# A change to a kernel

A Trainium2 kernel in raw Bass. Each change is traced through the code before it is run; then its result is given, and at the end why.

## The inputs

From the reference program:

~~~python
D_MODEL = 1024
BATCH = 1
SEQ = 1024
DEPTH = 1
CHUNK = 64
N_MEM = 256
EPS = 1e-6
GDN_HEADS = 4
GDN_DK = 128
GDN_DV = 128
CONV_K = 4
DSA_HEADS = 8
DSA_HD = 64
IDX_HEADS = 16
IDX_HD = 64
TOPK_MAX = 256
XA_HEADS = 4
XA_HD = 128
D_FF = ((8 * D_MODEL + 3 * 256 - 1) // (3 * 256)) * 256
GDN_KEY_DIM = GDN_HEADS * GDN_DK
GDN_VAL_DIM = GDN_HEADS * GDN_DV
GDN_CONV_CH = 2 * GDN_KEY_DIM + GDN_VAL_DIM
DSA_DIM = DSA_HEADS * DSA_HD
IDX_Q_DIM = IDX_HEADS * IDX_HD
IN_SPLITS = (GDN_CONV_CH, GDN_VAL_DIM, GDN_HEADS, GDN_HEADS,
             DSA_DIM, DSA_DIM, DSA_DIM, IDX_Q_DIM, IDX_HD, IDX_HEADS)
D_IN = GDN_CONV_CH + GDN_VAL_DIM + 2 * GDN_HEADS + 3 * DSA_DIM + IDX_Q_DIM + IDX_HD + IDX_HEADS
D_MIX = GDN_VAL_DIM + DSA_DIM
XA_DIM = XA_HEADS * XA_HD
kernel_name = "hybrid_gdn_dsa_memxattn_block"
_drawn_inputs = setup_inputs
def setup_inputs(seed: int = 0) -> dict:
    key = jax.random.key(seed)
    ks = jax.random.split(key, 24)
    f32 = jnp.float32
    def dense(k, fan_in, fan_out):
        return jax.random.normal(k, (DEPTH, fan_in, fan_out), f32) * fan_in ** -0.5
    def gain(k, n):
        return 1.0 + 0.02 * jax.random.normal(k, (DEPTH, n), f32)
    x = jax.random.normal(ks[0], (BATCH, SEQ, D_MODEL), f32)
    mem = jax.random.normal(ks[1], (BATCH, N_MEM, D_MODEL), f32)
    dt = jnp.exp(jax.random.uniform(ks[6], (DEPTH, GDN_HEADS), f32, np.log(1e-3), np.log(1e-1)))
    return {
        "x": x,
        "mem": mem,
        "g_mix": gain(ks[2], D_MODEL),
        "w_in": dense(ks[3], D_MODEL, D_IN),
        "conv_w": jax.random.normal(ks[4], (DEPTH, CONV_K, GDN_CONV_CH), f32) * CONV_K ** -0.5,
        "a_log": jnp.log(jax.random.uniform(ks[5], (DEPTH, GDN_HEADS), f32, 1.0, 16.0)),
        "dt_bias": dt + jnp.log(-jnp.expm1(-dt)),
        "g_gdn_out": gain(ks[7], GDN_DV),
        "g_q_dsa": gain(ks[8], DSA_HD),
        "g_k_dsa": gain(ks[9], DSA_HD),
        "w_out": dense(ks[10], D_MIX, D_MODEL),
        "g_xattn": gain(ks[11], D_MODEL),
        "g_mem": gain(ks[12], D_MODEL),
        "w_xq": dense(ks[13], D_MODEL, XA_DIM),
        "w_xkv": dense(ks[14], D_MODEL, 2 * XA_DIM),
        "g_xq": gain(ks[15], XA_HD),
        "g_xk": gain(ks[16], XA_HD),
        "w_xo": dense(ks[17], XA_DIM, D_MODEL),
        "g_ffn": gain(ks[18], D_MODEL),
        "w_gu": dense(ks[19], D_MODEL, 2 * D_FF),
        "w_down": dense(ks[20], D_FF, D_MODEL),
    }
def setup_inputs(seed=0):
    import zlib
    import numpy as np
    out = dict(_drawn_inputs(seed))
    spreads = {}
    factors = {'g_gdn_out': 6.555,
     'g_q_dsa': 8.0,
     'g_k_dsa': 8.0,
     'g_xattn': 8.0,
     'g_mem': 8.0,
     'g_xq': 8.0,
     'g_xk': 8.0,
     'g_ffn': 4.264}
    for name, (base, spread) in spreads.items():
        noise = np.random.default_rng([zlib.crc32(name.encode()), seed]).standard_normal(out[name].shape)
        drawn = base * np.exp(spread * noise) if base else spread * noise
        out[name] = __import__('jax').numpy.asarray(drawn.astype(out[name].dtype))
    for name, factor in factors.items():
        out[name] = (out[name] * factor).astype(out[name].dtype)
    return out
~~~

## The kernel

This version passes the check below. Parts that the changes do not touch are left out, as marked.

~~~python
from contextlib import ExitStack
import concourse.bass as bass
from concourse import mybir
F32 = mybir.dt.float32
F32R = mybir.dt.float32r
ALU = mybir.AluOpType
ACT = mybir.ActivationFunctionType
AX = mybir.AxisListType.X
P = 128
SEQ, D, N_MEM = 1024, 1024, 256
CHUNK = 64
KT = D // P
TT = SEQ // P
BANK = 512
# ... lines 15 to 40 left out
    def mark(self, ins, name, rnd=0):
        self.n += 1
        assert self.n == self.value(name, rnd), (name, rnd, self.n)
        ins.then_inc(self.sem, 1)
        return ins
    def wait(self, eng, name, rnd=0):
        eng.wait_ge(self.sem, self.value(name, rnd))
def chunks(n):
    return [(c, min(BANK, n - c)) for c in range(0, n, BANK)]
def build_layer(nc, x, mem, g_mix, w_in, conv_w, a_log, dt_bias, g_gdn_out, g_q_dsa, g_k_dsa, w_out,
                g_xattn, g_mem, w_xq, w_xkv, g_xq, g_xk, w_xo, g_ffn, w_gu, w_down, out):
    ctx = ExitStack()
    with ctx:
# ... lines 54 to 58 left out
        def steps(name, names):
            return Steps(sem(name), names)
# ... lines 61 to 72 left out
        Us = small("Us", CHUNK)
        Ms = small("Ms", CHUNK)
        I64 = small("I64", CHUNK)
# ... lines 76 to 107 left out
        X = at("X", [P, TT, D], 120)
# ... lines 109 to 126 left out
        QKm = at("QKm", [P, 2, BANK], 92)
        nkbd = at("nkbd", [P, 8 * P], 96)
        Tm = at("Tm", [P, BANK], 100)
        Xm = at("Xm", [P, BANK], 102)
# ... lines 131 to 134 left out
        S = at("S", [P, 2, BANK], 116)
# ... lines 136 to 155 left out
        gM = at("gM", [P, D], 202)
# ... lines 157 to 226 left out
        class Norm:
            def __init__(self, tag, X, n, dst, ready, flip=0, last=None):
                self.X, self.n, self.dst, self.ready, self.flip = X, n, dst, ready, flip
# ... lines 230 to 238 left out
        def norm_act(act, m, after=None):
# ... lines 240 to 243 left out
            for t in range(m.n):
# ... lines 245 to 247 left out
                act.activation(junk[:, t % 2, :], m.X[:, t, :], ACT.Square,
# ... lines 249 to 257 left out
        def norm_dve_lo(dve, m, t):
            for j in range(2):
                dve.wait_ge(m.hi, 2 * t + j + 1)
                dve.tensor_tensor(dst_of(m, 1, t, j), blocks(m.bank(t, j)),
                                  dst_of(m, 0, t, j).bitcast(F32), ALU.subtract).then_inc(m.lo, 1)
        def norm_pool_tile(pool, m, t, g_count):
# ... lines 264 to 268 left out
            link("p", pool, p_chain, pool.tensor_tensor(xn[:, t % 2, :], m.X[:, t, :], gB[:, :], ALU.mult))
            pool.wait_ge(m.rs, t + 1)
            pool.wait_ge(m.xn, t)
            pool.tensor_tensor(xn[:, t % 2, :], xn[:, t % 2, :], bc(rs[:, t:t + 1], [P, D]), ALU.mult).then_inc(m.xn, 1)
        def norm_dve_tile(dve, m, t, g_count):
            dve.wait_ge(m.sd, t + 1)
            dve.reciprocal(rs[:, t:t + 1], sd[:, t:t + 1]).then_inc(m.rs, 1)
            if m.last == m.n or t not in POOL_TILES:
# ... lines 277 to 283 left out
                dve.scalar_tensor_tensor(xn[:, t % 2, :], m.X[:, t, :], rs[:, t:t + 1], gB[:, :],
                                         ALU.mult, ALU.mult).then_inc(m.xn, 1)
# ... lines 286 to 322 left out
        def down_pe(pe, slots, split, blk, lhs, ready, after=None, third=None):
            for r in range(4):
                for s in range(2):
                    if r == 0:
                        pe.wait_ge(w_split, split - 1 + s)
                    if r % 2 == 0:
                        ready(s, r // 2)
                    for q in range(4):
                        t, h = (4 * r + q) // 2, q % 2
                        if third and (r, s, q) == (0, 0, 2):
                            third()
                        if s == 0 and (r or blk is not None):
                            pe.wait_ge(down_add, (0 if blk is None else blk) + 4 * r + q - 3)
                        whi, wlo = (WS[:, slots[s], a, h * BANK:(h + 1) * BANK] for a in (0, 1))
                        xhi, xlo = lhs(s, t)
                        acc = ps[:, 4 + q, :]
                        pe.matmul(acc, xlo, whi, start=(s == 0), stop=False)
                        pe.matmul(acc, xhi, wlo, start=False, stop=False)
                        mm = pe.matmul(acc, xhi, whi, start=False, stop=(s == 1))
                        if s == 1:
                            mm.then_inc(down_out, 1)
                        elif (r, q) == (3, 3):
                            mm.then_inc(first_done, 1)
                if after:
                    after(r)
        def down_dve(dve, blk, first=False, after=None):
            for o in range(16):
                t, h = o // 2, o % 2
                dve.wait_ge(down_out, blk + o + 1)
                if first:
                    dve.wait_ge(x_in[t // 2], 32)
                else:
                    dve.wait_ge(down_add, blk + o - 15)
                xs = X[:, t, h * BANK:(h + 1) * BANK]
                dve.tensor_tensor(xs, xs, ps[:, 4 + o % 4, :], ALU.add).then_inc(down_add, 1)
                if after and h:
                    after(t)
        small_ev = sem("small_evac")
        wba_tr, wba_ev = sem("wba_tr"), sem("wba_ev")
        qi_hi = sem("qi_hi")
        qi_lo = sem("qi_lo")
        dots_out, relu_out, acc_out = sem("dots_out"), sem("relu_out"), sem("score_acc")
        entries = [(a, j, t, c, w) for a in range(8) for j in range(2) for t in range(TT) if (t + 1) * P > TOPK
                   for c, w in chunks((t + 1) * P)]
        PER_A = len(entries) // 8
        PER_J = PER_A // 2
        conv_ev, silu_ev = sem("conv"), sem("silu")
        spilled = [sem("spilled0"), sem("spilled1")]
        topk = sem("topk")
        cols_ev = sem("cols_tr")
        cols_sb = sem("cols_sb")
        norm1 = Norm("n1", X, TT, HS, lambda e, t: e.wait_ge(x_in[t // 2], 16))
        nm_ss, nm_sd, nm_rs, nm_xn, nm_tr, nm_ev = (sem("nm_" + x) for x in ("ss", "sd", "rs", "xn", "tr", "ev"))
        kw_in = [sem("kw_in0"), sem("kw_in1")]
        kv_done, kv_ev = sem("kv_done"), sem("kv_evac")
        gM_in, kv_out, kv_in = sem("gM_in"), sem("kv_stored"), sem("kv_in")
        m_in = sem("mem_in")
        norm2 = Norm("n2", X, TT, HS, lambda e, t: e.wait_ge(down_add, 16 * 3 + 2 * t + 2),
                     last=TT - 2)
        norm3 = Norm("n3", X, TT, HS, lambda e, t: e.wait_ge(down_add, 16 * 5 + 2 * t + 2), last=TT - 2)
        LV = range(1, 6)
        g0p = steps("g0_pe", ["sums"] + [f"st{u}" for u in range(8)] + [f"bc{e}" for e in range(16)])
        g0a = steps("g0_act", ["beta", "abs", "exp", "ln", "ea"] + [f"sq{u}" for u in range(8)]
                    + ["sd", "ed", "erem", "last"])
        g0d = steps("g0_dve", ["z", "max", "sp", "g", "rs", "nbed"] + [f"n{e}" for e in range(16)])
        gp = steps("gdn_pe", ["k0", "k1", "v0", "v1", "GQ", "diff", "db0", "db1", "x0"]
                   + [f"{x}{s}" for s in LV for x in (("y", "zt", "z") if s < 5 else ("y", "zt"))] + ["w0", "w1"])
# ... lines 390 to 396 stand in the diff
        T_ON = 6
        td = steps("gpost_dve", ["r0"] + [f"on0{h}" for h in range(2)] + ["r1"] + [f"on1{h}" for h in range(2)]
                   + [f"y{i}" for i in range(TT)])
        ta = steps("gpost_act", [f"q{t}" for t in range(T_ON)] + ["sd0"] + [f"q{t}" for t in range(T_ON, TT)] + ["sd1"])
        z_in = sem("z_in")
        qk_in = [sem(f"qk_in{i}") for i in range(3)]
        d0p = steps("d0_pe", [f"st{e}" for e in range(16)] + [f"bc{e}" for e in range(16)])
        d0a = steps("d0_act", [f"sq{e}" for e in range(16)] + ["sd"])
        d0d = steps("d0_dve", ["rs"] + [f"n{e}" for e in range(16)])
        v_tr, v_ev = sem("v_tr"), sem("v_ev")
        lg, Lw, ex, rcp, nrm = (sem("dsa_" + x) for x in ("lg", "L", "exp", "r", "norm"))
        ptr, pta, ptd, pvd, dyb = (sem("dsa_" + x) for x in ("ptr", "pt_act", "pt_dve", "pv", "y"))
        duos = [(t, a) for q in range(TT // 2) for a in range(SH // 2) for t in (q, TT - 1 - q)]
        pt0 = [0]
        for t, a in duos:
            pt0.append(pt0[-1] + 2 * len(chunks((t + 1) * P)))
        def pt_banks(i):
            t = duos[i][0]
            per = chunks((t + 1) * P)
            return [(pt0[i] + hp * len(per) + k, hp, c, w) for hp in range(2) for k, (c, w) in enumerate(per)]
        def pt_bank(m):
            return (4, 5, 7)[m % 3]
        def pt_free(eng, m):
            if m % 2 == 0:
                eng.wait_ge(pta, m // 2 + 1)
            else:
                eng.wait_ge(ptd, m // 2 + 1)
        def xt_bank(j):
            return 4 if j < 7 else 0
        def xv_bank(j):
            return 6 if j < 7 else 2
        hs_hi, hs_lo = sem("hs_hi"), sem("hs_lo")
        YS = [(10, None), (11, 12), (13, 14), (0, 1), (2, 3), (4, 5), (6, 7), (8, 9)]
        def y_part(k, part):
            i = YS[k][part]
            return y0lo[:, :] if i is None else HS[:, i // KT, i % KT, :]
        xkp = steps("xk_pe", ["stat", "v0", "v1", "bc0", "bc1"])
        xka = steps("xk_act", ["sq", "sd", "v0", "v1"])
        xkd = steps("xk_dve", ["rs", "n0", "n1"])
        xu_done, xu_ev, xsq, xst, xsd, xrs = (sem("xq_" + x) for x in ("half", "evac", "sq", "sums", "sd", "rs"))
        xlg, x_max, xmx, xex, xr, xpn, xptr, xpte = (sem("xa_" + x) for x in (
            "lg", "rawmax", "max", "exp", "r", "pn", "ptr", "pt"))
        xov = sem("xa_ov")
        xo_, xohi, xolo = sem("xa_o"), sem("xa_ohi"), sem("xa_olo")
        f_sil, f_prod, f_hi, f_lo = sem("ff_silu"), sem("ff_prod"), sem("ff_hi"), sem("ff_lo")
        f_half = sem("ff_half")
        out_sem = sem("out_stored")
        def bc(ap, shape):
            return ap.to_broadcast(shape)
        PREP = ["in", "gq", "mask", "decay", "x0"] + [f"{x}{s}" for s in LV for x in "yz"] + ["w"]
        def half_unit(e):
            u, half = e // 2, e % 2
            return u, (kD if u < 4 else qD)[:, u % 4, half * BANK:(half + 1) * BANK], half
        DSA_PARTS = {0: ("top", 0, 0), 1: ("top", 0, 0), 2: ("on", 0, 0), 3: ("sq", 0, 8), 4: ("sq", 8, 16),
                     5: ("sd", 0, 0), 6: ("bc", 0, 8), 7: ("bc", 8, 16)}
        def gdn_order(prep, dsa, new_v=None, from_state=None, to_state=None, out=None):
            def run(step, c):
                if step:
                    step(c)
            for part in PREP:
                prep(0, part)
            for c in range(SEQ // CHUNK):
                run(new_v, c)
                if c < 12:
                    b, parts = c // 4 + 1, PREP[4 * (c % 4):4 * (c % 4) + 4]
                    prep(b, parts[0])
                    run(to_state, c)
# ... lines 464 to 477 left out
        def _(sp):
            def load(n, view=None, split_at=None):
# ... lines 480 to 486 left out
                elif N_OUT <= n < N_KV or n >= N_XO:
# ... lines 488 to 497 left out
            sp.dma_start(gM[:, :], g_mem[0:1, :].to_broadcast([P, D])).then_inc(gM_in, 16)
            for i in range(4):
                sp.dma_start(X[:, 2 * i:2 * i + 2, :], xv[:, 2 * i:2 * i + 2, :]).then_inc(x_in[i], 16)
# ... lines 501 to 529 left out
            gp.wait(sp, "w1", 3)
# ... lines 531 to 536 left out
            for i in (2, 3):
                sp.dma_start(X[:, 2 * i:2 * i + 2, :], xv[:, 2 * i:2 * i + 2, :]).then_inc(x_in[i], 16)
            sp.wait_ge(pvd, len(duos))
            for i in (0, 1):
                sp.dma_start(X[:, 2 * i:2 * i + 2, :], xv[:, 2 * i:2 * i + 2, :]).then_inc(x_in[i], 16)
# ... lines 542 to 560 left out
            for t in range(TT):
                sp.wait_ge(down_add, 16 * (PAIRS_FF + FFG - 1) + 2 * t + 2)
                sp.dma_start(out[0, t * P:(t + 1) * P, :], X[:, t, :]).then_inc(out_sem, 16)
            sp.wait_ge(out_sem, 16 * TT)
        @block.gpsimd
        def _(pool):
# ... lines 567 to 576 left out
            pool.memset(onesw[:, :], 0.0)
            pool.memset(blkw[:, :], 0.0)
            pool.memset(half_ones[:, :], 0.0)
            pool.memset(Lev[:, :], 0.0)
            pool.memset(Mblk[:, :], 1.0)
            step(pool.memset(Ublk[:, :], 1.0))
            pool.drain().then_inc(consts, 1)
            def split(n_split, slot, land, free, cols):
                pool.wait_ge(landed[slot], land)
                if free is not None:
                    pool.wait_ge(free[0], free[1])
                hi, lo, w = WS[:, slot, 0, 0:cols], WS[:, slot, 1, 0:cols], WR[:, slot, 0:cols]
                pool.tensor_tensor(hi, w, bc(zero1[:, 0:1], [P, cols]), ALU.add).then_inc(w_hi, 1)
                pool.wait_ge(w_hi, n_split + 1)
                pool.tensor_tensor(lo, w, hi.bitcast(F32), ALU.subtract).then_inc(w_split, 1)
            def split_of(n):
                free = None
                if n >= RING:
                    kind, count = freed[n - RING]
                    free = {"up": (unit_done, count), "first": (first_done, count), "pair": (down_out, 16 * count)}[kind]
                split(n, n % RING, landed_at[n], free, KT * N_SMALL if n == 0 else 1024)
            for n in range(RING):
                split_of(n)
            select(Ublk[:, :], [[1, P]], 0, -1)
            step(pool.memset(Ublk[0:CHUNK, CHUNK:P], 0.0))
            select(Mblk[:, :], [[-1, P]], -1, 1)
            step(pool.memset(Mblk[CHUNK:P, 0:CHUNK], 0.0))
            step(pool.memset(onesw[:, 31:32], 1.0))
            pool.memset(half_ones[0:CHUNK, 0:P], 1.0)
            pool.memset(half_ones[CHUNK:P, P:2 * P], 1.0)
            pool.memset(blkw[0:CHUNK, 30:31], 1.0)
            pool.memset(blkw[CHUNK:P, 31:32], 1.0)
            for r in (0, CHUNK):
                rows = slice(r, r + CHUNK)
                for dst, src in ((Us, Ublk), (Ms, Mblk), (I64, ident)):
                    pool.tensor_copy(dst[rows, :], src[rows, r:r + CHUNK])
                for s in range(6):
                    w = 1 << s
                    lev = Lev[rows, s * CHUNK:(s + 1) * CHUNK].rearrange("p (b c) -> p b c", c=2 * w)[:, :, 0:w]
                    nb = CHUNK // (2 * w)
                    step(pool.memset(lev, 1.0))
                    select(lev, [[-2 * w, nb], [0, w]], -w, 1)
                    select(lev, [[2 * w, nb], [0, w]], 2 * w - 1, -1)
            step(pool.iota(negdist[:, :], pattern=[[-1, SEQ]], base=SEQ - P, channel_multiplier=1,
                           allow_small_or_imprecise_dtypes=True))
            pool.drain().then_inc(consts, 1)
            for n in range(RING, N_OUT + RING):
                split_of(n)
            def v8(ap):
                return ap.rearrange("p (u c) -> p u c", c=CHUNK)
            def mask_of(m):
                return bc(m.unsqueeze(1), [P, 8, CHUNK])
            def prep(b, part):
                B = b % 2
                if part == "in":
                    if b:
                        gp.wait(pool, "w1", b - 1)
                    else:
                        g0d.wait(pool, "g")
                        g0a.wait(pool, "beta")
                    for dst, by, m, name in ((gMU[:, 0, :], gdec, Ms, "gM"), (gMU[:, 1, :], gdec, Us, "gU"),
                                             (Xm[:, :], beta, Ms, "bM")):
                        if b == 0 and name == "gM":
                            pool.wait_ge(met, 3 * MEET_MIX)
                        gl.mark(pool.tensor_tensor(v8(dst), bc(by[:, 8 * b:8 * b + 8].unsqueeze(2), [P, 8, CHUNK]),
                                                   mask_of(m[:, :]), ALU.mult), name, b)
                elif part == "mask":
# ... lines 644 to 655 stand in the diff
                        return
                    if s <= 2:
                        gd.wait(pool, "qd1", b)
                    else:
# ... lines 660 to 665 stand in the diff
                last = lastb[:, :].rearrange("p (a k) -> p a k", a=2)[:, :, 2 * (c + 1):2 * (c + 1) + 2]
                sd_.wait(pool, "S", c)
                sl_.mark(pool.tensor_tensor(Sl[:, :].rearrange("p (a l c) -> p a l c", a=2, l=2),
                                            S[:, (c + 1) % 2, :].rearrange("p (a l c) -> p a l c", a=2, l=2),
                                            bc(last.unsqueeze(3), [P, 2, 2, P]), ALU.mult), "Sl", c)
            gdn_order(prep, lambda part, e0, e1: None, to_state=decayed)
            for i, (t, a) in enumerate(duos):
                for hp in range(2):
                    j = 2 * i + hp
                    pool.wait_ge(rcp, j + 1)
                    p = L[:, i % 3, hp, 0:(t + 1) * P]
                    pool.tensor_tensor(p, p, bc(sm8[:, 16 + j % 8:17 + j % 8], [P, (t + 1) * P]), ALU.mult).then_inc(nrm, 1)
            for n in range(N_OUT + RING, N_FF):
                split_of(n)
                if n == N_KV:
                    for t in POOL_TILES:
                        norm_pool_tile(pool, norm2, t, 2)
            def ff_round(g, first=False):
                for j in range(PER):
                    slot = (N_FF + j) % RING
                    if j == 0:
                        pool.wait_ge(down_out, g * 16 + 16 * (PAIRS_FF - 1))
                        free = (f_half, g * 8 + 1)
                    elif j == 1:
                        free = (first_done, g + PAIRS_FF)
                    elif j == 2:
                        free = (down_out, g * 16 + 16 * PAIRS_FF)
                    else:
                        free = (f_half, g * 8 + (2 * (j - RING + 1) + 1))
                    split(g * PER + (N_FF + j), slot, g * 32 + (have[slot] + 16 * (1 + j // RING)), free, 1024)
                    if first and j == 0:
                        for t in POOL_TILES:
                            norm_pool_tile(pool, norm3, t, 3)
            ff_round(0, first=True)
            with pool.Fori(1, FFG) as g:
                ff_round(g)
        def tap(u, k):
            return cols_t[:, k * 12 + u:k * 12 + u + 1]
        gO, gK, gXQ, gXK, gXKQ = (cols_t[:, c:c + 1] for c in (48, 50, 54, 52, 55))
        def wcol(c0, n):
            return wba[:, :].rearrange("p (t c) -> p t c", c=24)[:, :, c0:c0 + n]
        def by_head(t, c0=0):
            return t[:, c0:c0 + 32].rearrange("p (c l) -> p c l", l=2)
        def both(src, hl):
            return QKV[:, src + 2 * hl:src + 2 * hl + 2, :].rearrange("p a t -> p (a t)")
        def unit_of(u, c0=0, c1=SEQ // CHUNK):
            return both(u // 4 * 4, u % 2).rearrange("p (c a k) -> p a c k", a=2, k=CHUNK)[:, u % 4 // 2, c0:c1, :]
        def by_chunks(ap):
            return ap.rearrange("p (c k) -> p c k", k=CHUNK)
        def pairs_of(c):
            for hl in range(2):
                for hh in range(2):
                    yield 2 * (c % 4) + hl, hl, hh, slice(CHUNK * hh, CHUNK * hh + CHUNK)
        @block.tensor
        def _(pe):
            pe.wait_ge(consts, 1)
            for t in range(2):
                pe.wait_ge(nm_xn, t + 1)
                for j in range(2):
                    for k in range(4):
                        mm = pe.transpose(ps[:, 4 + 2 * t + j, k * P:(k + 1) * P],
                                          xn[:, t, (4 * j + k) * P:(4 * j + k + 1) * P], ident[:, :])
                    mm.then_inc(nm_tr, 1)
            for a in range(8):
                norm_pe_tile(pe, norm1, a)
                pe.wait_ge(nm_ev, 4)
                pe.wait_ge(kw_in[a % 2], 16 * (a // 2 + 1))
# ... lines 733 to 814 left out
                    for e in range(4 * (v - 12), 4 * (v - 12) + 4):
                        u, half = e // 2, e % 2
                        if e >= 4:
                            g0d.wait(pe, f"n{e - 4}")
                        g, j = 2 * (u % 2) + half, u // 2
                        mm = pe.matmul(ps[:, 4 + e % 4, :], bc(pick(g, j), [32, P]), rsT[32 * g:32 * g + 32, :],
                                       start=True, stop=True)
                        g0p.mark(mm, f"bc{e}")
            meet(0, pe)
            def per_unit(b, fn):
                for ul in range(8):
                    for par in range(2):
                        r = slice(CHUNK * par, CHUNK * par + CHUNK)
                        mm = fn(ul, par, r)
                return mm
            def prep(b, part):
                B = b % 2
                if part == "in":
                    if b:
                        gd.wait(pe, "TT5", b - 1)
                        ga.wait(pe, "w1", b - 1)
                    for src, b0 in ((4, 0), (8, 2)):
                        for j in range(2):
                            for q in range(4):
                                c, hl = 4 * b + 2 * j + q // 2, q % 2
                                mm = pe.transpose(ps[:, b0 + j, q * P:(q + 1) * P], both(src, hl)[:, c * P:(c + 1) * P],
                                                  ident[:, :])
                            gp.mark(mm, ("k" if src == 4 else "v") + str(j), b)
                elif part == "gq":
                    gd.wait(pe, "kd1", b)
                    def gq(bank, src):
                        def fn(ul, par, r):
                            c0 = (4 * b + ul // 2) * P + par * CHUNK
                            c = slice(c0, c0 + CHUNK)
                            return pe.matmul(ps[r, bank, ul * CHUNK:(ul + 1) * CHUNK], both(4, ul % 2)[:, c],
                                             both(src, ul % 2)[:, c], start=True, stop=True)
                        return fn
                    per_unit(b, gq(0, 4))
                    gp.mark(per_unit(b, gq(1, 0)), "GQ", b)
                    gd.wait(pe, "vb1", b)
                    gl.wait(pe, "gU", b)
                    pe.matmul(ps[:, 2, :], Ublk[:, :], gMU[:, 0, :], start=True, stop=True)
                    gp.mark(pe.matmul(ps[:, 3, :], Mblk[:, :], gMU[:, 1, :], start=True, stop=True), "diff", b)
                elif part == "decay":
                    ga.wait(pe, "gQ", b)
                    for j in range(2):
                        for q in range(4):
                            col = 8 * b + 4 * j + q
                            mm = pe.matmul(ps[:, 2 + j, q * P:(q + 1) * P], bc(gdec[:, col:col + 1], [P, P]),
                                           Ublk[:, :], start=True, stop=True)
                        gp.mark(mm, f"db{j}", b)
                elif part == "x0":
                    gl.wait(pe, "X0", b)
                    gp.mark(per_unit(b, lambda ul, par, r: pe.matmul(
                        ps[r, 0, ul * CHUNK:(ul + 1) * CHUNK], Xm[r, ul * CHUNK:(ul + 1) * CHUNK], I64[r, :],
                        start=True, stop=True)), "x0", b)
                elif part[0] in "yz":
                    s = int(part[1])
                    def tri(bank, lhs, rhs):
                        return per_unit(b, lambda ul, par, r: pe.matmul(
                            ps[r, bank, ul * CHUNK:(ul + 1) * CHUNK], lhs[r, ul * CHUNK:(ul + 1) * CHUNK],
                            rhs[r, ul * CHUNK:(ul + 1) * CHUNK], start=True, stop=True))
                    if part[0] == "y":
                        gl.wait(pe, f"X{s}", b)
                        gd.wait(pe, f"TT{s - 1}", b)
                        gp.mark(tri(0, gam[:, s % 2, :], TTm[:, B, :]), f"y{s}", b)
                    else:
                        ga.wait(pe, f"y{s}", b)
                        if s > 1:
                            gd.wait(pe, f"T{s - 1}", b)
                        gp.mark(tri(1, Tm[:, :], Ym[:, :]), f"zt{s}", b)
                        if s < 5:
                            gp.mark(tri(2, Ym[:, :], Tm[:, :]), f"z{s}", b)
                elif part == "w":
                    gd.wait(pe, "TT5", b)
                    for ul in range(8):
                        for par in range(2):
                            r = slice(CHUNK * par, CHUNK * par + CHUNK)
                            c = slice(ul * CHUNK, (ul + 1) * CHUNK)
                            mm = pe.matmul(ps[:, 2 + par, c], nkbd[r, ul * P:(ul + 1) * P], TTm[r, B, c],
                                           start=True, stop=True)
                            if ul == 7:
                                gp.mark(mm, f"w{par}", b)
            def new_v(c):
# ... lines 899 to 905 stand in the diff
                    sa_.wait(pe, "vn", c - 1)
                for ul, hl, hh, r in pairs_of(c):
                    mm = pe.matmul(ps[r, 4, hl * P:(hl + 1) * P], TTm[r, B, ul * CHUNK:(ul + 1) * CHUNK],
# ... lines 909 to 914 stand in the diff
                        mm = pe.matmul(ps[r, 4, hl * P:(hl + 1) * P], wTt[:, B, w0:w0 + CHUNK],
                                       S[:, c % 2, h * P:(h + 1) * P], start=False, stop=(hl == 1), skip_group_check=True)
                sp_.mark(mm, "v", c)
            def from_state(c):
                B = (c // 4) % 2
                if c:
                    sa_.wait(pe, "ot", c - 1)
                    for ul, hl, hh, r in pairs_of(c):
                        w0, h = ul * P + CHUNK * hh, 2 * hh + hl
                        pe.matmul(ps[r, 5, hl * P:(hl + 1) * P], qdec[:, B, w0:w0 + CHUNK],
                                  S[:, c % 2, h * P:(h + 1) * P], start=(hl == 0), stop=False, skip_group_check=True)
            def to_state(c):
                B = (c // 4) % 2
                sa_.wait(pe, "vn", c)
                for ul, hl, hh, r in pairs_of(c):
                    mm = pe.matmul(ps[:, 6 + hh, hl * P:(hl + 1) * P], kdec[r, B, ul * P:(ul + 1) * P],
                                   vn[r, hl * P:(hl + 1) * P], start=True, stop=True)
                sp_.mark(mm, "s", c)
            def out(c):
                B = (c // 4) % 2
                for ul, hl, hh, r in pairs_of(c):
                    mm = pe.matmul(ps[r, 5, hl * P:(hl + 1) * P], QKm[r, B, ul * CHUNK:(ul + 1) * CHUNK],
                                   vn[r, hl * P:(hl + 1) * P], start=(c == 0 and hl == 0), stop=(hl == 1),
                                   skip_group_check=True)
                sp_.mark(mm, "o", c)
            def dsa(part, e0, e1):
                for e in range(e0, e1):
                    u, src, half = half_unit(e)
                    if part == "sq":
                        d0a.wait(pe, f"sq{e}")
                        g, j = e % 4, e // 4
                        mm = pe.matmul(ps[32 * g:32 * g + 32, 3, :], blkw[:, 30 - 2 * j:62 - 2 * j], sqh[:, e % 2, :],
                                       start=(j == 0), stop=(j == 3), skip_group_check=True)
                        d0p.mark(mm, f"st{e}")
                    elif part == "bc":
                        d0d.wait(pe, "rs")
                        if e >= 4:
                            d0d.wait(pe, f"n{e - 4}")
                        g, j = e % 4, e // 4
                        for hp in range(2):
                            mm = pe.matmul(ps[SD * hp:SD * (hp + 1), e % 4, :], bc(pick(g, 2 * j + hp), [32, SD]),
                                           rsH[32 * g:32 * g + 32, :], start=True, stop=True)
                        d0p.mark(mm, f"bc{e}")
            gdn_order(prep, dsa, new_v, from_state, to_state, out)
            meet(0, pe)
            pe.wait_ge(qk_in[2], 16)
            for t in range(TT):
                if t >= 2:
                    pe.wait_ge(v_ev, t - 1)
                for a in range(4):
                    mm = pe.transpose(ps[:, 6 + t % 2, a * P:(a + 1) * P], vraw[:, a, t * P:(t + 1) * P], ident[:, :])
                mm.then_inc(v_tr, 1)
            for t in range(TT):
                td.wait(pe, "on11")
                if t >= 2:
                    td.wait(pe, f"y{t - 2}")
                for c in (2 * t, 2 * t + 1):
                    for ul, hl, hh, r in pairs_of(c):
                        o = hl * P + (c % 2) * CHUNK
                        mm = pe.transpose(ps[:, 2 * (t % 2) + hh, o:o + CHUNK],
                                          both(0, hl)[r, c * P:(c + 1) * P], ident[r, r])
                tp.mark(mm, f"tr{t}")
            meet(0, pe)
            def logits(i):
                t, a = duos[i]
                if i:
# ... lines 981 to 1107 left out
            def last_job(r):
                if r == 0:
                    xtrans(7)
                elif r == 1:
# ... lines 1112 to 1149 left out
        def _(act):
# ... lines 1151 to 1271 left out
            def prep(b, part):
                B = b % 2
                if part == "gq":
                    if b:
                        gp.wait(act, "w1", b - 1)
                    gp.wait(act, "diff", b)
                    ga.mark(act.activation(gam[:, 0, :], ps[:, 2, :], ACT.Exp), "gA", b)
                    ga.mark(act.activation(gam[:, 1, :], ps[:, 3, :], ACT.Exp), "gQ", b)
                elif part == "decay":
                    gd.wait(act, "Q1", b)
                    for j in range(2):
                        gp.wait(act, f"db{j}", b)
                        ga.mark(act.activation(gam[:, j, :], ps[:, 2 + j, :], ACT.Exp), f"e{j}", b)
                elif part[0] == "y":
                    gp.wait(act, part, b)
                    ga.mark(act.activation(Ym[:, :], ps[:, 0, :], ACT.Copy), part, b)
                elif part == "w":
                    if b >= 2:
                        sp_.wait(act, "o", 4 * (b - 1) - 1)
                    for j in range(2):
                        gp.wait(act, f"w{j}", b)
                        ga.mark(act.activation(wTt[:, B, j * BANK:(j + 1) * BANK], ps[:, 2 + j, :], ACT.Copy),
# ... lines 1294 to 1307 left out
            def dsa(part, e0, e1):
                if part == "on":
                    o_rms(0, 0, T_ON)
                elif part == "sq":
# ... lines 1312 to 1318 left out
                elif part == "sd":
# ... lines 1320 to 1327 left out
            def out(c):
                sp_.wait(act, "o", c)
                if c % 4 == 0:
                    gd.wait(act, "qd1", c // 4)
# ... lines 1332 to 1436 left out
        def _(dve):
# ... lines 1438 to 1440 left out
            for t in range(2):
# ... lines 1442 to 1444 left out
                dve.scalar_tensor_tensor(xn[:, t, :], M0[:, t, :], rs[:, 64 + t:65 + t], gM[:, :],
                                         ALU.mult, ALU.mult).then_inc(nm_xn, 1)
            dve.wait_ge(nm_tr, 4)
            norm_dve(dve, norm1, 1)
            for half in range(HALVES):
                dve.wait_ge(small_ev, half + 1)
                c = slice(half * BANK, (half + 1) * BANK)
                for r in (0, SD):
                    ins = dve.tensor_tensor(kI[r:r + SD, 1, c], ps[0:SD, half, :], kI[0:SD, 0, c].bitcast(F32),
                                            ALU.subtract)
            ins.then_inc(up_freed, 1)
            def queries_lo(a):
                for half, (c0, w) in enumerate(SCORED):
                    c = slice(c0, c0 + w)
                    dve.wait_ge(qi_hi, 2 * a + half + 1)
                    for j in range(2):
                        r, o = slice(SD * j, SD * j + SD), slice(SD * (1 - j), SD * (2 - j))
                        ins = dve.tensor_tensor(qI[o, a % 2, j, c], up_bank(a + 1, half)[r, 0:w],
                                                qI[r, a % 2, j, c].bitcast(F32), ALU.subtract)
# ... lines 1464 to 1471 left out
            clink(dve.tensor_tensor(gXKQ, gXK, gXQ, ALU.mult))
            for j in range(2):
                xkp.wait(dve, f"bc{j}")
                xkd.mark(dve.scalar_tensor_tensor(kv0[:, 0, j * BANK:(j + 1) * BANK], kr[:, 2 * j:2 * j + 2, :].rearrange(
                    "p a c -> p (a c)"), gXKQ, ps[:, 6 + j, :], ALU.mult, ALU.mult), f"n{j}")
            for e, (a, j, t, c, w) in enumerate(entries):
# ... lines 1478 to 1482 left out
                if e < PER_J:
                    dve.tensor_scalar(acc, relu[:, e % 3, 0:w], weight, None, ALU.mult).then_inc(acc_out, 1)
                else:
                    dve.wait_ge(acc_out, e + 1 - PER_J)
                    dve.scalar_tensor_tensor(acc, relu[:, e % 3, 0:w], weight, acc, ALU.mult,
# ... lines 1488 to 1507 left out
            for u in range(12):
# ... lines 1509 to 1512 left out
                clink(dve.tensor_scalar(y, r[:, 0:SEQ], tap(u, 0), None, ALU.mult))
                for k in range(1, 4):
                    ins = dve.scalar_tensor_tensor(y, r[:, k:k + SEQ], tap(u, k), y, ALU.mult, ALU.add)
# ... lines 1516 to 1518 left out
                if u == 0:
# ... lines 1520 to 1527 left out
                    g0d.mark(dve.scalar_tensor_tensor(by_head(gdec), by_head(gtmp, 64), -1.0, bc(alB[:, :].unsqueeze(1), [P, 16, 2]),
                                                      ALU.mult, ALU.mult), "g")
                top_rounds(2)
            def unit_norms(e0):
                for e in range(e0, e0 + 4):
                    u, x = e // 2, unit_of(e // 2, 8 * (e % 2), 8 * (e % 2) + 8)
                    g0p.wait(dve, f"bc{e}")
                    g0d.mark(dve.scalar_tensor_tensor(x, x, GD ** -0.5 if u < 4 else 1.0,
                                                      by_chunks(ps[:, 4 + e % 4, :]), ALU.mult, ALU.mult), f"n{e}")
            dve.wait_ge(consts, 2)
            clink(dve.scalar_tensor_tensor(negdist[:, :], negdist[:, :], -1.0, negdist[:, :], ALU.mult, ALU.min))
            clink(dve.memset(negdist[0:CHUNK, SEQ - CHUNK:SEQ], -BIG))
            for v in range(14):
                top_rounds(3)
                if v == 9:
# ... lines 1543 to 1545 left out
                    g0d.mark(dve.scalar_tensor_tensor(nbed[:, :], gtmp[:, 96:128], -1.0, beta[:, :], ALU.mult,
                                                      ALU.mult), "nbed")
# ... lines 1548 to 1555 left out
            def v8(ap):
                return ap.rearrange("p (u c) -> p u c", c=CHUNK)
            def prep(b, part):
                B = b % 2
                if part == "in":
                    if b >= 2:
                        sp_.wait(dve, "o", 4 * (b - 1) - 1)
                    if b:
                        gp.wait(dve, "w1", b - 1)
                    for tl in range(2):
                        sc = slice(8 * b + 4 * tl, 8 * b + 4 * tl + 4)
                        gp.wait(dve, f"k{tl}", b)
                        for dst, by, name in ((nkbd[:, tl * BANK:(tl + 1) * BANK], nbed, "nk"),
                                              (kdec[:, B, tl * BANK:(tl + 1) * BANK], erem, "kd")):
                            gd.mark(dve.tensor_tensor(v4(dst), v4(ps[:, tl, :]), bc(by[:, sc].unsqueeze(2), [P, 4, P]),
                                                      ALU.mult), f"{name}{tl}", b)
                    for tl in range(2):
                        sc = slice(8 * b + 4 * tl, 8 * b + 4 * tl + 4)
                        gp.wait(dve, f"v{tl}", b)
                        gd.mark(dve.tensor_tensor(v4(vb[:, B, tl * BANK:(tl + 1) * BANK]), v4(ps[:, 2 + tl, :]),
                                                  bc(beta[:, sc].unsqueeze(2), [P, 4, P]), ALU.mult), f"vb{tl}", b)
                elif part == "mask":
                    gp.wait(dve, "GQ", b)
                    ga.wait(dve, "gA", b)
                    gl.wait(dve, "bM", b)
                    gd.mark(dve.tensor_tensor(Am[:, :], ps[:, 0, :], gam[:, 0, :], ALU.mult), "A1", b)
                    ga.wait(dve, "gQ", b)
                    gd.mark(dve.tensor_tensor(QKm[:, B, :], ps[:, 1, :], gam[:, 1, :], ALU.mult), "Q1", b)
                elif part == "decay":
                    for j in range(2):
                        ga.wait(dve, f"e{j}", b)
                        tok = slice((4 * b + 2 * j) * P, (4 * b + 2 * j + 2) * P)
                        q = QKV[:, 0:4, :].rearrange("p (l a) t -> p l (a t)", l=2)[:, :, tok]
                        gd.mark(dve.tensor_tensor(by_chunk(qdec[:, B, j * BANK:(j + 1) * BANK]),
                                                  q.rearrange("p l (c k) -> p c l k", k=P), by_chunk(gam[:, j, :]),
                                                  ALU.mult), f"qd{j}", b)
                    if b:
                        top_rounds(1)
                elif part == "x0":
                    gp.wait(dve, "x0", b)
                    gd.mark(dve.tensor_tensor(v8(TTm[:, B, :]), bc(I64[:, :].unsqueeze(1), [P, 8, CHUNK]),
                                              v8(ps[:, 0, :]), ALU.subtract), "TT0", b)
                    if b:
                        top_rounds(1)
                elif part[0] == "z":
                    s = int(part[1])
                    gp.wait(dve, f"zt{s}", b)
                    gd.wait(dve, f"TT{s - 1}", b)
                    gd.mark(dve.tensor_tensor(TTm[:, B, :], TTm[:, B, :], ps[:, 1, :], ALU.subtract), f"TT{s}", b)
                    if s < 5:
                        gp.wait(dve, f"z{s}", b)
                        gl.wait(dve, "T0", b)
                        if s > 1:
                            gd.wait(dve, f"T{s - 1}", b)
                        gd.mark(dve.tensor_tensor(Tm[:, :], Tm[:, :], ps[:, 2, :], ALU.subtract), f"T{s}", b)
# ... lines 1611 to 1617 left out
                    sd_.mark(dve.tensor_tensor(new, Sl[:, :].rearrange("p (a c) -> p a c", a=2), kv, ALU.add), "S", c)
                else:
                    sd_.mark(dve.tensor_copy(new, kv), "S", c)
            def scale_o(i, t0, t1):
# ... lines 1622 to 1625 left out
                for hl in range(2):
                    o = both(0, hl)[:, 2 * t0 * P:2 * t1 * P].rearrange("p (c k) -> p c k", k=P)
                    td.mark(dve.tensor_tensor(o, o, bc(ro[:, :, hl:hl + 1], [P, 2 * (t1 - t0), P]), ALU.mult), f"on{i}{hl}")
            def logit_bias(t):
# ... lines 1630 to 1633 left out
                else:
                    clink(dve.tensor_scalar(s, s, TAKEN, -BIG, ALU.is_gt, ALU.mult))
                    clink(dve.tensor_tensor(s, s, nd, ALU.add))
            def dsa(part, e0, e1):
                if part == "top":
                    top_rounds(2)
                elif part == "on":
                    top_rounds(len(PAIRS) * ROUNDS)
                    scale_o(0, 0, T_ON)
                elif part == "sq":
                    for t in range(e0 // 2, e1 // 2):
                        logit_bias(t)
                elif part == "sd":
                    d0a.wait(dve, "sd")
                    d0d.mark(dve.reciprocal(rsH[:, :], sdH[:, :]), "rs")
                elif part == "bc":
                    for e in range(e0, e1):
                        u, src, half = half_unit(e)
                        d0p.wait(dve, f"bc{e}")
                        d0d.mark(dve.scalar_tensor_tensor(src, src, gK if u < 4 else cols_t[:, 52 + u:53 + u], ps[:, e % 4, :],
                                                          ALU.mult, ALU.mult), f"n{e}")
# ... lines 1655 to 1659 left out
            for t in range(TT):
# ... lines 1661 to 1663 left out
                td.mark(dve.scalar_tensor_tensor(y, o, gO, z, ALU.mult, ALU.mult), f"y{t}")
# ... lines 1665 to 1688 left out
            def y_lo(k):
                src = yA[:, k, :] if k < 4 else yB[:, k - 4, :]
                dve.wait_ge(hs_hi, k + 1)
                dve.tensor_tensor(y_part(k, 1), src, y_part(k, 0).bitcast(F32), ALU.subtract).then_inc(hs_lo, 1)
# ... lines 1693 to 1722 left out
            def x_lo(h):
                dve.wait_ge(xohi, h + 1)
                dve.tensor_tensor(HS[:, 1, h, :], Ox[:, h, :], HS[:, 0, h, :].bitcast(F32), ALU.subtract).then_inc(xolo, 1)
            for j in range(8):
# ... lines 1727 to 1736 left out
                dve.tensor_tensor(sm8[:, 4 * p:4 * p + 4], raw_max, r4, ALU.mult).then_inc(xmx, 1)
# ... lines 1738 to 1747 left out
                dve.tensor_tensor(pv, pv, bc(inv.unsqueeze(2), [P, 4, N_MEM]), ALU.mult).then_inc(xpn, 1)
# ... lines 1749 to 1758 left out
            with dve.Fori(0, FFG) as g:
                for f in range(2):
                    dve.wait_ge(f_hi, g * 4 + (2 * f + 1))
                    dve.wait_ge(f_lo, g * 4 + (2 * f + 1))
                    for half in range(HALVES):
# ... lines 1764 to 1766 left out
                        dve.tensor_tensor(prod[:, c], sil[:, c], ps[:, 2 + half, :], ALU.mult).then_inc(f_prod, 1)
                        dve.wait_ge(f_hi, g * 4 + (2 * f + half + 2))
                        dve.tensor_tensor(AS[:, f, 1, c], prod[:, c], AS[:, f, 0, c].bitcast(F32),
                                          ALU.subtract).then_inc(f_lo, 1)
# ... lines 1771 to 1787 left out
~~~

## The check

Each version is built for the chip and then run in the instruction-level simulator with its race detector on. The run must end, and the outputs must be finite and agree with the reference within bounds. A version can fail by a data race, a semaphore race, a deadlock, NaN or inf, wrong values, a read of memory that it has not written, or a refusal by the build. The simulator fills memory that was never written with NaN and refuses most reads of bytes that still belong to an earlier tile. The race detector takes semaphore waits and drains, with what follows from them, as order. Queue order serves between TensorE's matmuls and transposes, except in the row-tile case below; on another engine it does not order a compute instruction's write after an earlier compute instruction's read, whatever the distance. It also counts as data races, when nothing orders them, two engines on one PSUM bank and 32-partition quadrant, reads included; two matmuls from different row tiles of one tiling mode into one bank and quadrant; and two Pool instructions in which different Q7 cores both read or both write the same 16 partitions, the cores being counted from each operand's start partition. A wait on an engine's compute instruction covers its earlier compute instructions. Most reads of SBUF or PSUM bytes last written under another tensor's name are refused, padding included.

## Change 1, to the kernel above

~~~diff
--- before.py
+++ after.py
@@ -390,7 +390,7 @@
         gd = steps("gdn_dve", ["nk0", "kd0", "nk1", "kd1", "vb0", "vb1", "A1", "Q1", "qd0", "qd1", "TT0"]
                    + [f"{x}{s}" for s in LV for x in (("TT", "T") if s < 5 else ("TT",))])
         ga = steps("gdn_act", ["gA", "gQ", "e0", "e1"] + [f"y{s}" for s in LV] + ["w0", "w1"])
-        gl = steps("gdn_pool", ["gM", "gU", "bM", "A", "Q", "X0", "T0"] + [f"X{s}" for s in LV])
+        gl = steps("gdn_pool", ["gM", "gU", "bM", "A", "X0", "X1", "T0", "X2", "Q", "X3", "X4", "X5"])
         sp_, sd_ = steps("scan_pe", ["v", "s", "o"]), steps("scan_dve", ["S"])
         sa_, sl_ = steps("scan_act", ["vn", "ot"]), steps("scan_pool", ["Sl"])
         tp = steps("gpost_pe", [f"tr{i}" for i in range(TT)])
@@ -644,12 +644,8 @@
                     gd.wait(pool, "A1", b)
                     gl.wait(pool, "bM", b)
                     gl.mark(pool.tensor_tensor(Am[:, :], Am[:, :], Xm[:, :], ALU.mult), "A", b)
-                    gd.wait(pool, "Q1", b)
-                    gl.mark(pool.tensor_tensor(v8(QKm[:, B, :]), v8(QKm[:, B, :]), mask_of(Us[:, :]), ALU.mult), "Q", b)
                     gl.wait(pool, "A", b)
                     gl.mark(pool.tensor_tensor(v8(Xm[:, :]), v8(Am[:, :]), mask_of(Lev[:, 0:CHUNK]), ALU.mult), "X0", b)
-                    gl.wait(pool, "X0", b)
-                    gl.mark(pool.tensor_tensor(v8(Tm[:, :]), mask_of(I64[:, :]), v8(Xm[:, :]), ALU.subtract), "T0", b)
                 elif part[0] == "z" or part == "decay":
                     s = 1 if part == "decay" else int(part[1]) + 1
                     if s > 5:
@@ -660,6 +656,12 @@
                         gp.wait(pool, f"y{s - 2}", b)
                     gl.mark(pool.tensor_tensor(v8(gam[:, s % 2, :]), v8(Am[:, :]),
                                                mask_of(Lev[:, s * CHUNK:(s + 1) * CHUNK]), ALU.mult), f"X{s}", b)
+                    if s == 1:
+                        gl.wait(pool, "X0", b)
+                        gl.mark(pool.tensor_tensor(v8(Tm[:, :]), mask_of(I64[:, :]), v8(Xm[:, :]), ALU.subtract), "T0", b)
+                    elif s == 2:
+                        gd.wait(pool, "Q1", b)
+                        gl.mark(pool.tensor_tensor(v8(QKm[:, B, :]), v8(QKm[:, B, :]), mask_of(Us[:, :]), ALU.mult), "Q", b)
             def decayed(c):
                 if c + 1 == SEQ // CHUNK:
                     return
@@ -899,7 +901,6 @@
                 b = c // 4
                 B = b % 2
                 if c % 4 == 0:
-                    ga.wait(pe, "w1", b)
                     gd.wait(pe, "TT5", b)
                     gl.wait(pe, "X5", b)
                 if c:
@@ -909,6 +910,8 @@
                                    vb[r, B, ul * P:(ul + 1) * P], start=(hl == 0), stop=(c == 0 and hl == 1),
                                    skip_group_check=True)
                 if c:
+                    if c % 4 == 0:
+                        ga.wait(pe, "w1", b)
                     sd_.wait(pe, "S", c - 1)
                     for ul, hl, hh, r in pairs_of(c):
                         w0, h = BANK * hh + ul * CHUNK, 2 * hh + hl
~~~

### Trace

1. Hunks, in the diff's order.
 - `gl`: the Pool step list is reordered from gM, gU, bM, A, Q, X0, T0, X1..X5 to gM, gU, bM, A, X0, X1, T0, X2, Q, X3, X4, X5. Every `gl` wait value follows from it.
 - Pool `mask`: the Q product (`QKm[:, B, :]` by `Us`) and the T0 subtraction (`Tm` from `I64` and `Xm`) leave this part.
 - Pool `decay`/`z`: T0 is issued after X1 (s == 1), Q after X2 (s == 2).
 - PE `new_v`: `ga.wait(pe, "w1", b)` leaves the head of a block's first chunk.
 - PE `new_v`: the same wait comes back before the `wTt` matmuls, only when c is non-zero and `c % 4 == 0`.

2. Do the Pool marks match the list? `mark` asserts `self.n == self.value(name, rnd)`. PREP runs in, gq, mask, decay, x0, y1, z1, y2, z2, and so on. Pool issues:
 - `in`: gM, gU, bM (1 to 3)
 - `mask`: A, X0 (4, 5)
 - `decay`: X1, T0 (6, 7)
 - `z1`: X2, Q (8, 9)
 - `z2` to `z4`: X3, X4, X5 (10 to 12)
 - `z5`: s = 6, returns.
 The list gives the same twelve places. Later rounds repeat the order, so the assertion holds. There is no build refusal here.

3. Operands of the moved Pool instructions: both are the old instructions, on SBUF tensors `Tm`, `I64`, `Xm`, `QKm`, `Us`, with unchanged shapes. GpSimd touches no PSUM here, which is what the Trainium skill's page on PSUM requires. T0 has `gl.wait(pool, "X0", b)` before its read of `Xm`, so that Pool read after write is ordered. X1 reads `Am` after the `gl.wait(pool, "A", b)` in `mask`.

4. Readers of `QKm` after Q moves. PE `out(c)` reads `QKm[r, B, ...]` and has no Q wait of its own. At `c % 4 == 0`, `new_v` runs `gl.wait(pe, "X5", b)`. X5 is place 12 and Q is place 9, and a wait on an engine's compute instruction covers its earlier compute instructions. For c = 0, c = 4, c = 8 and c = 12 this comes ahead of the `out` of that block. Chunks 1 to 3 of a block follow on PE, which has already waited. On the writing side, Q waits for `Q1`, DVE's write of the same bytes. The Q move closes by the X5 wait.

5. Readers of `Tm` after T0 moves. There are three in the printed code.
 - DVE `z{s}`: `gl.wait(dve, "T0", b)` stands before `Tm` minus `ps[:, 2, :]`. That reader names T0.
 - PE `zt{s}`: `tri(1, Tm[:, :], Ym[:, :])`.
 - PE `z{s}`: `tri(2, Ym[:, :], Tm[:, :])`.
 Which wait gives PE the T0 write at s = 1? The PE `z` part has `ga.wait(pe, f"y{s}", b)` and, only for `s > 1`, `gd.wait(pe, f"T{s - 1}", b)`. At s = 1 only `y1` on ACT remains. In the `y` part just before, PE runs `gl.wait(pe, f"X{s}", b)`, that is X1, and `gd.wait(pe, "TT0", b)`.

6. The value of that X1 wait, round 0. In the old list T0 was place 7 and X1 place 8, so waiting for X1 covered T0. In the new list X1 is place 6 and T0 place 7. PE waits for `gl` at 6, so T0 may still be running or not yet begun.

7. Can T0 reach PE by another path at b = 0?
 - `TT0` (DVE) waits on `gp` x0; DVE earlier waited for `gl` bM, `ga` gA and gQ, and `ga` e0 and e1. None is later than X1 on Pool.
 - `gp` x0 on PE waits `gl` X0, place 5.
 - `y1` on ACT waits `gp` y1, which waits for X1 and TT0. Its chain ends at place 6.
 - The first DVE wait on T0 is in DVE's `z1`, after `gp.wait(dve, "zt1", b)`, so it comes behind the PE read instead of ahead of it.
 - For block 0, `gdn_order` runs all of `for part in PREP: prep(0, part)` before any scan step, so no `Sl` or `S` semaphore helps.
 Nothing orders Pool's write of `Tm` before the reads by the `zt1` and `z1` matmuls at b = 0.

8. Would timing save it? Between X1's increment and `zt1`, PE runs sixteen y1 matmuls and ACT copies `ps[:, 0, :]` to `Ym`, while Pool runs one [128, 512] subtraction. T0 may well land first, so the values may be right. The detector, however, takes only semaphore waits and drains as order between Pool and PE, and the Trainium skill's overview states that engines are independent and synchronise only through semaphores. A late T0 at b = 0 would also expose bytes of `Tm` not yet written under that name, but that needs an unlucky schedule.

9. Later rounds, for instance b = 1: `x0`, `y1`, `z1`, `y2` come at c = 1. PE's printed `z` code has the same waits, so the direct order is missing there too. The rest of the interleaving is left out, and the finding does not need it.

10. The moved `w1` wait. At c = 0 no `wTt` is read, since `if c:` guards it. At c = 1, with b = 0, the new wait is skipped (`c % 4` is 1), yet `wTt[:, 0, ...]` is read. Is w1 covered? `sa_.wait(pe, "vn", c - 1)` waits for vn of chunk 0. vn(0) is an ACT instruction of the scan, and ACT's `prep(0, "w")` comes before the scan in `gdn_order`, so waiting for vn(0) covers the earlier w0 and w1 writes. At c = 4, 8 and 12 the wait stands directly ahead of the `wTt` matmuls. Banks 2 and 3 are protected by `ga.wait(pe, "w1", b - 1)` in PE's `in`, which is untouched. This hunk closes.

11. Overwrites of what T0 reads or writes. The next round's bM writes `Xm` after `gp.wait(pool, "w1", b - 1)`; w1 on PE follows TT5 on DVE, and DVE has by then waited for T0. T0's own write of `Tm` in round b + 1 follows the same w1, so the previous round's PE reads of `Tm` are over. Both hold.

12. Weighing. The step order, the Q move and the w1 move close. The T0 move loses the order that the X1 wait used to give: Pool's write of `Tm` and PE's read in `zt1` are unordered in block 0 on every schedule. A read of unwritten bytes or wrong values would need T0 to be late. The forecast is a data race on `Tm` between Pool and TensorE.

Verdict before the run: it fails with a data race (chance of passing: 4 in 100).

### Result

The version failed with a data race.

~~~text
RaceCondition: Single-core race (core 0)
READ(Tm_105) without proper synchronization with prior op WRITE(Tm_105) which is Pool instruction #155, but this READ is only synchronized with Pool instructions through #154.
Prior Instruction I-708 :  PL TensorTensor wait:S[gdn_pool]>=5 out=[dt.float32@Tm_105_set:[[512, 128], [1, 512]]] in=[dt.float32@I64_54_set:[[64, 128], [0, 8], [1, 64]], dt.float32@Xm_106_set:[[512, 128], [1, 512]]] op=AluOpType.subtract  update:S[gdn_pool]++1
Current Instruction I-3920 :  PE Matmult wait:S[gdn_act]>=5 out=[dt.float32@ps_set+512:[[4096, 64], [1, 64]]] in=[dt.float32@Ym_107_set:[[512, 64], [1, 64]], dt.float32@Tm_105_set:[[512, 64], [1, 64]]] start_tensor_calc=True stop_tensor_calc=True tile_size=(64, 64) tile_position=(0, 0) 
~~~

## Trying a fix

Steps 5 to 7 found this fault. Pool instruction #155, I-708, is `T0`, which writes `Tm` at place 7; the `zt1` matmul I-3920 reads it, ordered only through #154, `X1`. PE needs a `T0` wait when s is 1, which leaves the new order intact.

~~~diff
--- before.py
+++ after.py
@@ -885,4 +885,6 @@
                         if s > 1:
                             gd.wait(pe, f"T{s - 1}", b)
+                        else:
+                            gl.wait(pe, "T0", b)
                         gp.mark(tri(1, Tm[:, :], Ym[:, :]), f"zt{s}", b)
                         if s < 5:
~~~

The wait puts Pool's write of `Tm` ahead of `zt1` and the later `z1` matmuls in all four blocks. For s above 1 the DVE wait follows `T0` already. No mark or count changes. `T0` needs only `X0` and the waits ahead of `X1`, all met before `zt1`, so no cycle should arise. The remaining risk is a hidden fault from the `Q` or `w1` move in left-out lines; the printed waits cover both, so a pass is likely. Chance of passing: 92 in 100.

The patched version passed the check.

The run confirms the cause; the patched version was not run on a chip. The added wait cures the fault: it supplies the missing order and gives up no part of the change, as `y1` still need not wait for `T0`. No other printed place needs mending. For `w1` at chunk 1, step 10 leans on ACT's `vn` code, which is left out, but the printed `ga.wait(pe, "w1", b - 1)` in PE's `in` comes ahead of that chunk too. Neither the `Q` move nor the `w1` move was tested alone.

## Why change 1 failed

The deciding rule, from the check's terms, is that only semaphore waits and drains order Pool against PE. In the passing kernel PE's wait for X1 protected `zt1`, because T0 stood ahead of X1 on Pool.

A chip is exposed too: the Trainium skill's overview says engines run in parallel, synchronise only through semaphores, and that unsynchronised access to the same memory is a real hazard. Whether T0 usually lands first is not run.

The trace in hindsight. Steps 6 and 7 decided it, and they hold.

The patched version keeps the moved Q and the moved `w1` wait and passes, which agrees with steps 4 and 10, though step 10 leans on ACT's `vn` code, left out. Step 9's opening for later rounds is closed by the same wait. Step 8's late T0 exposing unwritten bytes stays not run. No second fault showed.

To carry over. When steps counted on one semaphore are reordered, list each reader that was covered only by a wait on a later step, and recheck that the awaited step still stands behind its producer for every engine that reads, not only for the engine that names the producer.
